# A change to a kernel

A Trainium2 kernel in Tile for eight cores. Each change is traced through the code before it is run; then its result is given, and at the end why.

## The inputs

From the reference program:

~~~python
D_MODEL = 2048
BATCH = 1
SEQ = 512
DEPTH = 1
N_META = 16
EPS = 1e-6
MLA_HEADS = 16
Q_LORA = 512
KV_LORA = 512
QK_NOPE = 128
QK_ROPE = 64
V_HEAD = 128
ROPE_THETA = 10000.0
Q_BLOCK = 128
SSM_WIDTH = 1024
SSM_GROUP = 16
SSM_GROUPS = SSM_WIDTH // SSM_GROUP
SSM_STATE = 64
DT_MIN = 1e-3
DT_MAX = 1e-1
N_BRANCH = 2
D_FF = -(-8 * D_MODEL // (3 * 256)) * 256
OFF_Q = Q_LORA
OFF_KV = OFF_Q + KV_LORA
OFF_KR = OFF_KV + QK_ROPE
OFF_U = OFF_KR + SSM_WIDTH
IN_WIDTH = OFF_U + N_BRANCH * D_MODEL
kernel_name = "hybrid_mla_s5_gated_block"
~~~

The reference program's inputs, by name, type and shape, before any split over the cores:

~~~text
x: bfloat16 [1, 512, 2048]
meta_tokens: bfloat16 [16, 2048]
norm_mix: bfloat16 [1, 2048]
w_in: bfloat16 [1, 2048, 6208]
norm_q: bfloat16 [1, 512]
w_q_up: bfloat16 [1, 512, 3072]
norm_kv: bfloat16 [1, 512]
w_kv_up: bfloat16 [1, 512, 4096]
w_attn_proj: bfloat16 [1, 2048, 2048]
ssm_lambda_re: bfloat16 [1, 64, 64]
ssm_lambda_im: bfloat16 [1, 64, 64]
ssm_log_step: bfloat16 [1, 64]
ssm_b_re: bfloat16 [1, 64, 64, 16]
ssm_b_im: bfloat16 [1, 64, 64, 16]
ssm_c_re: bfloat16 [1, 64, 16, 64]
ssm_c_im: bfloat16 [1, 64, 16, 64]
ssm_d: bfloat16 [1, 64, 16]
w_glu_val: bfloat16 [1, 1024, 2048]
w_glu_gate: bfloat16 [1, 1024, 2048]
w_out: bfloat16 [1, 2048, 2048]
norm_ffn: bfloat16 [1, 2048]
w_ffn_gate: bfloat16 [1, 2048, 5632]
w_ffn_up: bfloat16 [1, 2048, 5632]
w_ffn_down: bfloat16 [1, 5632, 2048]
norm_final: bfloat16 [2048]
~~~

## The kernel

This version passes the check below. Parts that the changes do not touch are left out, as marked.

~~~python
import math
import numpy as np
import concourse.bass as bass
from concourse import mybir
AF = mybir.ActivationFunctionType
ALU = mybir.AluOpType
AX = mybir.AxisListType
BF = mybir.dt.bfloat16
HF = mybir.dt.float16
F32 = mybir.dt.float32
ALL = ("core_a", "core_b", "hbm")
GROUPS = [list(range(8))]
D = 2048
T = 528
NT = 512
NM = 16
EPS = 1e-6
OFF_KR = 1024
OFF_U = 1088
OFF_G = 2112
FF = 704
NC = 132
INV2PI = 0.15915494309189535
TWOPI = 6.283185
MAGIC = 12582912.0
NEG = -1.0e30
# ... lines 27 to 48 left out
class Arena:
    def __init__(self, pool, limit):
        self.pool, self.limit, self.used = pool, limit, []
    def __call__(self, name, shape, dtype, life):
# ... lines 53 to 63 left out
        return self.pool.tile(shape, dtype, name=name, tag=name, offset=off)
def _host_tables():
    half = 32
    freqs = (10000.0 ** (-np.arange(half, dtype=np.float32) / half)).astype(np.float32)
    ang = np.arange(T, dtype=np.float32)[:, None] * freqs[None, :]
    c, s = np.cos(ang).T, np.sin(ang).T
    cos = np.concatenate([c, c, c, c], 0)
    sin = np.concatenate([-s, s, -s, s], 0)
    return np.concatenate([cos, sin], 1).astype(np.float16)
ORDERED = {mybir.EngineType.PE, mybir.EngineType.DVE, mybir.EngineType.Activation, mybir.EngineType.Pool}
def kernel(tc, ins, outs):
    with tc.manual_schedule(engines=ORDERED):
        _body(tc, ins, outs)
def _body(tc, ins, outs):
    nc = tc.nc
    out = outs[0]
    V, S, G, PE = nc.vector, nc.scalar, nc.gpsimd, nc.tensor
    pid = nc.partition_id()
    streams = [0]
    def gather(dst, src, pattern="R p f -> S p R f"):
        streams[0] += 1
        with tc.collective(replica_groups=GROUPS, shared_outs=[dst], sems=1, stream=f"s{streams[0] % 4}") as cc:
            (recv,) = cc.sems
            inc = cc.remote_dma_broadcast_einops(dst, src, remote_sem=recv, repeat=pattern)
            cc.wait_inc(recv, inc, acquire=[dst])
    def after(dma, inst):
        tc.add_manual_dep(dma.ins, inst.ins.name,
                          mybir.DependencyInfo(mybir.DependencyClass.Sync, mybir.DependencyReason.DATA), reason="order of loads")
    with tc.sbuf_pool(name="sb", bufs=1) as pool, tc.psum_pool(name="pp", bufs=1) as pp:
        al = Arena(pool, 207 * 1024)
        def P1(name="ps", dtype=F32, w=512):
            return pp.tile([128, w], dtype, tag="ps", bufs=4, name=name)
        def P2(name="ps2"):
            return pp.tile([128, 1024], F32, tag="ps2", bufs=2, name=name)
# ... lines 98 to 113 left out
        c_eps, c_sc, c_q = cst[:, 0:1], cst[:, 1:2], cst[:, 2:3]
# ... lines 115 to 117 left out
        def load_x(q):
            nc.sync.dma_start(out=xq[q][:], in_=ins["x"][0, :, 512 * q:512 * q + 512].rearrange("(i p) c -> p i c", p=128))
        def load_w(q):
            nc.sync.dma_start(out=wqkv[q][:], in_=w_in[0, 512 * q:512 * q + 512, bass.ds(pid * 128, 128)].rearrange("(k p) c -> p k c", p=128))
# ... lines 122 to 137 left out
        for g2 in range(2):
            nc.sync.dma_start(out=lst[64 * g2:64 * g2 + 64, :], in_=ins["ssm_log_step"][0].rearrange("(j g) -> g j", g=2)[g2:g2 + 1].to_broadcast([64, 4]))
        wu = al("wu", [128, 16, 128], BF, (0, 2))
        def load_u(z):
            nc.sync.dma_start(out=wu[:, 8 * z:8 * z + 8], in_=w_in[0, 1024 * z:1024 * z + 1024, bass.ds(pid * 128 + OFF_U, 128)].rearrange("(k p) c -> p k c", p=128))
# ... lines 143 to 149 left out
        def load_g(b, z):
            return nc.sync.dma_start(out=wg[:, b, 8 * z:8 * z + 8], in_=w_in[0, 1024 * z:1024 * z + 1024, bass.ds(pid * 256 + OFF_G + b * D, 256)].rearrange("(k p) c -> p k c", p=128))
# ... lines 152 to 163 left out
        G.affine_select(out=selm[:], in_=selm[:], compare_op=ALU.is_ge, fill=0.0, base=0, pattern=[[-8, 16]], channel_multiplier=1)
        G.affine_select(out=selm[:], in_=selm[:], compare_op=ALU.is_ge, fill=0.0, base=7, pattern=[[8, 16]], channel_multiplier=-1)
# ... lines 166 to 178 left out
        wqg = []
        def lat_mm(k):
            for c in range(2):
                PE.matmul(lat_ps[:, 512 * c:512 * c + 264], lhsT=wqg[k // 4][:, k % 4, :], rhs=xT[:, k, 264 * c:264 * c + 264],
                          start=(k == 0), stop=(k == 15))
        def square(q, i):
            S.activation(junk[:], xq[q][:, i, :], AF.Square, accum_out=ss[:, i, q:q + 1])
        mylat = al("mylat", [128, T + 76], HF, (0, 1))
# ... lines 187 to 201 left out
        def two(ap):
            return ap.rearrange("p (c n) -> p c n", c=2)
        def tiny(name, w=4):
            return al(name, [128, w], F32, L4)
# ... lines 206 to 212 left out
        def v4(ap, b):
            return ap.rearrange("p (j m) -> p j m", j=4)
        def bc(ap, m):
            return ap.unsqueeze(2).to_broadcast([128, 4, m])
        den, t1, t2, nr = tiny("den"), tiny("t1"), tiny("t2"), tiny("nr")
        df = tiny("df")
        def scale_w(q):
            t = al(f"wqg{q}", [128, 4, 128], HF, (0, 0))
            (V if q == 2 else G).tensor_tensor(t[:], wqkv[q][:], gmb[:, 4 * q:4 * q + 4].unsqueeze(2).to_broadcast([128, 4, 128]), ALU.mult)
            wqg.append(t)
# ... lines 223 to 247 left out
        G.affine_select(out=tri[:], in_=tri[:], compare_op=ALU.is_ge, fill=NEG, base=0,
                        pattern=[[-1, 128]], channel_multiplier=1)
# ... lines 250 to 256 left out
        for k in range(16):
# ... lines 258 to 289 left out
            if kk == 1 or k == 11:
                for i in (3,) if k in (1, 5, 11) else (2,) if k == 9 else ():
                    V.scalar_tensor_tensor(junk2[:], xq[q][:, i, :], 1.0, xq[q][:, i, :], ALU.mult, ALU.mult, accum_out=ss[:, i, q:q + 1])
            if k == 12:
                psm = P1("psm")
                PE.matmul(psm[0:16, 0:1], lhsT=selm[:], rhs=ssm[:, 0:1], start=True, stop=True)
                V.tensor_copy(sst[0:16, 0:1], psm[0:16, 0:1])
            if k == 13:
                V.tensor_reduce(sst[:, 1:5], ss[:], AX.X, ALU.add)
                lnt = al("lnt", [128, 5], F32, (0, 1))
                rbt = al("rbt", [128, 5], F32, (0, 1))
                rb2t = al("rb2t", [128, 5], F32, (0, 3))
                rbp = al("rbp", [128, 2, 5], BF, (0, 1))
                S.activation(lnt[:], sst[:], AF.Ln, bias=c_eps, scale=1.0 / D)
                S.activation(rbt[:], lnt[:], AF.Exp, scale=-0.5)
                S.activation(rb2t[:], lnt[:], AF.Exp, scale=-1.0)
            if k >= 4:
                lat_mm(k - 4)
        V.tensor_copy(rbp[:, 0, :], rbt[:])
        V.tensor_tensor(rbp[:, 1, :], rbt[:], rbp[:, 0, :], ALU.subtract)
        lat_mm(12)
        lat_mm(13)
        lat_mm(14)
        lat_mm(15)
        ebm, eb = P1("ebm"), P1("eb")
        for z in range(2):
            PE.matmul(ebm[:, 0:NM], lhsT=rbp[:, z, 0:1].to_broadcast([128, 128]), rhs=ident[:, 0:NM], start=(z == 0), stop=(z == 1))
        for i in range(4):
            for z in range(2):
                PE.matmul(eb[:, 128 * i:128 * i + 128], lhsT=rbp[:, z, i + 1:i + 2].to_broadcast([128, 128]), rhs=ident[:], start=(z == 0), stop=(z == 1))
        latv = two(lat_ps[:])[:, :, 0:264]
        def hT_on(E, k):
            if E is S:
                S.activation(hT[:, k, :], xT[:, k, :], AF.Copy, scale=gmf[:, k:k + 1])
            else:
                V.tensor_scalar(hT[:, k, :], xT[:, k, :], gmf[:, k:k + 1], None, ALU.mult)
        hT_on(S, 15)
        hT_on(S, 14)
        S.activation(rb[:, 0:NM], ebm[:, 0:NM], AF.Copy)
        S.activation(rb[:, NM:264], eb[:, 0:248], AF.Copy)
        S.activation(rb[:, 264:T], eb[:, 248:512], AF.Copy)
        S.activation(two(latsq[:]), latv, AF.Square)
        hT_on(V, 0)
        hT_on(V, 1)
        hT_on(V, 2)
        wkg = al("wkg", [128, 16, 128], HF, (1, 2))
        V.tensor_tensor(wkg[:, :, 0:64], wkr[:], gmb[:].unsqueeze(2).to_broadcast([128, 16, 64]), ALU.mult)
        V.tensor_copy(wkg[:, :, 96:128], wkg[:, :, 0:32])
        V.tensor_copy(wkg[:, :, 64:96], wkg[:, :, 32:64])
        hT_on(V, 3)
        kr_ps = P1("krps")
        u_ps = P2("ups")
        order = [0, 1, 2, 15, 14, 3, 13, 4, 5, 12, 11, 6, 7, 10, 8, 9]
        def u_mm(n):
            k = order[n]
            for c in range(2):
                PE.matmul(u_ps[:, 512 * c:512 * c + 264], lhsT=wu[:, k, :], rhs=hT[:, k, 264 * c:264 * c + 264],
                          start=(n == 0), stop=(n == 15))
        for n in range(3):
            u_mm(n)
        for k in range(16):
            PE.matmul(kr_ps[:, 0:66], lhsT=wkg[:, k, :], rhs=xT[:, k, bass.ds(pid * 66, 66)], start=(k == 0), stop=(k == 15))
            if k == 5:
                u_mm(3)
            if k == 10:
                u_mm(4)
        ka = al("ka", [64, 66], F32, (1, 3))
        kb = al("kb", [64, 66], F32, (1, 3))
        V.scalar_tensor_tensor(mylat[:, 0:264], lat_ps[:, 0:264], glatf[:, 0:1], rb[:, 0:264], ALU.mult, ALU.mult)
        V.scalar_tensor_tensor(mylat[:, 264:T], lat_ps[:, 512:776], glatf[:, 0:1], rb[:, 264:T], ALU.mult, ALU.mult)
        for k in (4, 5):
            hT_on(V, k)
        V.tensor_tensor(ka[:], kr_ps[0:64, 0:66], ropek[0:64, 0, :], ALU.mult)
        V.tensor_tensor(kb[:], kr_ps[64:128, 0:66], ropek[64:128, 1, :], ALU.mult)
        CH = [(0, 128)] + [(NM + 128 * i, NM + 128 * i + 128) for i in range(4)]
        st_ps = P1("stps")
        for c, (a, b) in enumerate(CH):
            PE.matmul(st_ps[:, c:c + 1], lhsT=latsq[:, a:b], rhs=ones[:, 0:1], start=True, stop=True)
        V.tensor_tensor(ka[:], ka[:], kb[:], ALU.add)
        mst = mylat[:, T:T + 10].bitcast(BF).rearrange("p (c z) -> p c z", z=2)
        V.tensor_copy(mst[:, :, 0], st_ps[:, 0:5])
        V.tensor_tensor(mylat[0:64, T + 10:T + 76], ka[:], rb[0:64, bass.ds(pid * 66, 66)], ALU.mult)
        mylat_i = V.tensor_tensor(mst[:, :, 1], st_ps[:, 0:5], mst[:, :, 0], ALU.subtract)
        lat = al("lat", [128, 8, T + 76], HF, (1, 3))
        gather(lat[:], mylat[:])
        S.activation(mg[:], lm[:], AF.Exp)
        for k in (13, 12, 11, 10, 9):
            hT_on(S, k)
        hT_on(V, 6)
        hT_on(V, 7)
        hT_on(V, 8)
        for n in range(5, 16):
            u_mm(n)
        wqs = al("wqs", [128, 4, 128], BF, (0, 3))
        wqp = al("wqp", [128, 4, 128], BF, (0, 3))
        after(nc.sync.dma_start(out=bre[:], in_=ins["ssm_b_re"][0].rearrange("(j g) n p -> (g n) j p", g=2)), mylat_i)
        after(nc.sync.dma_start(out=bim[:], in_=ins["ssm_b_im"][0].rearrange("(j g) n p -> (g n) j p", g=2)), mylat_i)
        wkv = al("wkv", [128, 4, 512], BF, (1, 3))
        d = nc.sync.dma_start(out=wkv[:], in_=ins["w_kv_up"][0].rearrange("(k p) c -> p k c", p=128))
        after(d, mylat_i)
        for i, n in enumerate(("ssm_c_re", "ssm_c_im")):
            after(nc.sync.dma_start(out=cn[i][:], in_=ins[n][0].rearrange("g p n -> (g p) n").unsqueeze(1).to_broadcast([128, 2, 64])), mylat_i)
        for t in range(4):
            after(nc.sync.dma_start(out=dbf[32 * t:32 * t + 32, :], in_=ins["ssm_d"][0].rearrange("(j g) p -> (g p) j", g=2)), mylat_i)
        after(rope_d(), mylat_i)
        for b, z in ((1, 0), (1, 1)):
            after(load_g(b, z), mylat_i)
        wgu = [al(f"wgu{c}", [128, 4, 2 * FF], BF, ((4, 4, 5, 5)[c], 7)) for c in range(4)]
        def load_ffn(c, dep, parts=(0, 1, 2)):
            t = wgu[c]
            rows = slice(512 * c, 512 * c + 512)
            g_, u_ = ins["w_ffn_gate"][0, rows, :], ins["w_ffn_up"][0, rows, :]
            for n, (o, src) in enumerate(((t[:, :, 0:FF], g_), (t[:, :, FF:FF + 64], u_[:, 640:704]), (t[:, :, FF + 64:2 * FF], u_[:, 0:640]))):
                if n in parts:
                    d = nc.sync.dma_start(out=o, in_=src.rearrange("(k p) c -> p k c", p=128))
                    after(d, dep)
# ... lines 406 to 408 left out
        U = al("U", [128, 4, NC], BF, (2, 4))
        EC = al("EC", [128, 4 * NC], BF, (1, 4))
        ES = al("ES", [128, 4 * NC], BF, (1, 4))
# ... lines 412 to 415 left out
        def s5_tables():
            V.tensor_tensor(v4(tha[:], NC), tau4[:].unsqueeze(2).to_broadcast([128, 4, NC]),
                            cio[:, 0:NC].unsqueeze(1).to_broadcast([128, 4, NC]), ALU.mult)
            for rr, a in ((rnc, 0.25), (rns, 0.0)):
                V.tensor_scalar(rr[:], tha[:], a, MAGIC, ALU.add, ALU.add)
                V.scalar_tensor_tensor(rr[:], rr[:], MAGIC, tha[:], ALU.subtract, ALU.subtract)
            V.tensor_copy(rho[:], v4(mg[:], 7)[:, :, 3:4].to_broadcast([128, 4, NC]))
            V.memset(rho[:, :, 0:1], 0.0)
            V.tensor_tensor(den[:], lr[:], lr[:], ALU.mult)
            V.tensor_tensor(t2[:], li[:], li[:], ALU.mult)
            V.tensor_tensor(den[:], den[:], t2[:], ALU.add)
            V.reciprocal(den[:], den[:])
        def s5_sin():
            S.activation(cs[:], cs[:], AF.Sin, scale=TWOPI)
            S.activation(EC[:], rnc[:], AF.Sin, scale=-TWOPI, bias=c_q)
            S.activation(ES[:], rns[:], AF.Sin, scale=-TWOPI)
            S.preload_act_table_set("natural_log_exp_and_others")
# ... lines 433 to 445 left out
        def s5_b():
            G.tensor_tensor(ar[:], mg[:], cs[:, 0:28], ALU.mult)
            G.tensor_tensor(ai[:], mg[:], cs[:, 28:56], ALU.mult)
            a1r, a1i = v4(ar[:], 7)[:, :, 0], v4(ai[:], 7)[:, :, 0]
            G.tensor_scalar(nr[:], a1r, -1.0, None, ALU.add)
            G.tensor_tensor(t1[:], nr[:], lr[:], ALU.mult)
            G.tensor_tensor(t2[:], a1i, li[:], ALU.mult)
            G.tensor_tensor(cfr[:], t1[:], t2[:], ALU.add)
            G.tensor_tensor(cfr[:], cfr[:], den[:], ALU.mult)
            G.tensor_tensor(t1[:], a1i, lr[:], ALU.mult)
            G.tensor_tensor(t2[:], nr[:], li[:], ALU.mult)
            G.tensor_tensor(cfi[:], t1[:], t2[:], ALU.subtract)
            G.tensor_tensor(cfi[:], cfi[:], den[:], ALU.mult)
            G.tensor_tensor(u1[:], bc(cfr[:], 16), bre[:], ALU.mult)
            G.tensor_tensor(u2[:], bc(cfi[:], 16), bim[:], ALU.mult)
            G.tensor_tensor(u3[:], bc(cfr[:], 16), bim[:], ALU.mult)
            G.tensor_tensor(u4[:], bc(cfi[:], 16), bre[:], ALU.mult)
            G.tensor_tensor(bbr[:], u1[:], u2[:], ALU.subtract)
            G.tensor_tensor(bbi[:], u3[:], u4[:], ALU.add)
            arb = v4(ar[:], 7)[:, :, 4:7].unsqueeze(3).to_broadcast([128, 4, 3, 16])
            aib = v4(ai[:], 7)[:, :, 4:7].unsqueeze(3).to_broadcast([128, 4, 3, 16])
            br3 = bbr[:].unsqueeze(2).to_broadcast([128, 4, 3, 16])
            bi3 = bbi[:].unsqueeze(2).to_broadcast([128, 4, 3, 16])
            G.tensor_tensor(x1[:], arb, br3, ALU.mult)
            G.tensor_tensor(x2[:], aib, bi3, ALU.mult)
            G.tensor_tensor(x3[:], arb, bi3, ALU.mult)
            G.tensor_tensor(x4[:], aib, br3, ALU.mult)
            for g2 in range(2):
                rows, cols = slice(64 * g2, 64 * g2 + 64), slice(16 * g2, 16 * g2 + 16)
                G.tensor_tensor(Wr[rows, :, 0:3, cols], x1[rows], x2[rows], ALU.subtract)
                G.tensor_copy(Wr[rows, :, 3, cols], bbr[rows])
                G.tensor_tensor(Wi[rows, :, 0:3, cols], x3[rows], x4[rows], ALU.add)
                G.tensor_copy(Wi[rows, :, 3, cols], bbi[rows])
        def s5_c():
            arb = v4(ar[:], 7)[:, :, 0:4].unsqueeze(3).to_broadcast([128, 4, 4, 32])
            aib = v4(ai[:], 7)[:, :, 0:4].unsqueeze(3).to_broadcast([128, 4, 4, 32])
            cr4 = ctr[:].unsqueeze(2).to_broadcast([128, 4, 4, 32])
            ci4 = cti[:].unsqueeze(2).to_broadcast([128, 4, 4, 32])
            G.tensor_copy(df[:], dbf[:])
            G.tensor_tensor(y1[:], arb, cr4, ALU.mult)
            G.tensor_tensor(y2[:], aib, ci4, ALU.mult)
            G.tensor_tensor(y3[:], arb, ci4, ALU.mult)
            G.tensor_tensor(y4[:], aib, cr4, ALU.mult)
            G.tensor_tensor(Vr[:], y1[:], y2[:], ALU.add)
            G.tensor_tensor(Vi[:], y3[:], y4[:], ALU.subtract)
        def s5_dd():
            for j in range(4):
                V.tensor_scalar(dd[:, j, :], ident[:], df[:, j:j + 1], None, ALU.mult)
        def s5_ct():
            for i, ct in enumerate((ctr, cti)):
                tp = P1("ctp", BF, 1024)
                PE.transpose(tp[:, 0:128], cn[i][:].rearrange("p a n -> p (a n)"), ident[:])
                for g2 in range(2):
                    rows = slice(64 * g2, 64 * g2 + 64)
                    V.tensor_scalar(ct[rows, :, 16 * g2:16 * g2 + 16],
                                    tp[rows, 0:128].rearrange("p (j c) -> p j c", j=4)[:, :, 16 * g2:16 * g2 + 16],
                                    1.0 if i == 0 else -1.0, None, ALU.mult)
        def s5_wt():
            for i, w in enumerate((Wr, Wi)):
                tp = P1("wtp", BF, 1024)
                for j in range(4):
                    PE.transpose(tp[:, 128 * j:128 * j + 128], w[:, j, 0:4, :].rearrange("p i c -> p (i c)"), ident[:])
                S.activation(Wt[:, i].rearrange("p j c -> p (j c)"), tp[:, 0:512], AF.Copy)
        mpsl = []
        def s5_mt_mm():
            mps = P1("mps")
            mpsl.append(mps)
            PE.matmul(mps[:], lhsT=ident[:], rhs=dd[:].rearrange("p j c -> p (j c)"), start=True, stop=False)
            for j in range(4):
                for t in range(4):
                    o = mps[:, 128 * j + 32 * t:128 * j + 32 * t + 32]
                    PE.matmul(o, lhsT=Wr[:, j, 3 - t:7 - t, :], rhs=ctr[:, j, :], start=False, stop=False)
                    PE.matmul(o, lhsT=Wi[:, j, 3 - t:7 - t, :], rhs=cti[:, j, :], start=False, stop=(j == 3 and t == 3))
        dd = al("dd", [128, 4, 128], BF, (1, 4))
        def s5_mt():
            S.activation(Mt[:].rearrange("p j c -> p (j c)"), mpsl[0][:], AF.Copy)
        LS = (3, 4)
        wrb, wib = al("wrb", [128, T], BF, LS), al("wib", [128, T], BF, LS)
# ... lines 524 to 527 left out
        def s5_inject():
            for i, dst in enumerate((wrb, wib)):
                ps = P2("wps2")
                for j in range(4):
                    o = 512 * (j // 2) + NC * (j % 2)
                    PE.matmul(ps[:, o:o + NC], lhsT=Wt[:, i, j, :], rhs=U[:, j, :], start=True, stop=True)
                S.activation(two(dst[:]), two(ps[:])[:, :, 0:264], AF.Copy)
        def scan_a():
            V.tensor_tensor(sa[:], wrb[:], EC[:], ALU.mult)
            V.tensor_tensor(sb[:], wib[:], ES[:], ALU.mult)
            G.tensor_tensor(sc[:], wib[:], EC[:], ALU.mult)
            G.tensor_tensor(sd[:], wrb[:], ES[:], ALU.mult)
            V.tensor_tensor(wr2[:], sa[:], sb[:], ALU.add)
            G.tensor_tensor(wi2[:], sc[:], sd[:], ALU.subtract)
        def scan_b(i):
            rf_ = rho[:].rearrange("p j c -> p (j c)")
            V.tensor_tensor_scan((wrb, wib)[i][:], rf_, (wr2, wi2)[i][:], 0.0, ALU.mult, ALU.add)
        def scan_c():
            V.tensor_tensor(sa[:], wrb[:], EC[:], ALU.mult)
            V.tensor_tensor(sb[:], wib[:], ES[:], ALU.mult)
            G.tensor_tensor(sc[:], wrb[:], ES[:], ALU.mult)
            G.tensor_tensor(sd[:], wib[:], EC[:], ALU.mult)
            V.tensor_tensor(Xr[:].rearrange("p j c -> p (j c)"), sa[:], sb[:], ALU.subtract)
        def scan_d():
            V.tensor_tensor(Xi[:].rearrange("p j c -> p (j c)"), sc[:], sd[:], ALU.add)
# ... lines 553 to 555 left out
        def s5_y():
            y_ps = P1("yps")
            for j in range(4):
                o = y_ps[:, 128 * j:128 * j + 128]
                PE.matmul(o, lhsT=Mt[:, j, :], rhs=U[:, j, 4:NC], start=True, stop=False)
                PE.matmul(o, lhsT=Vr[:, j].rearrange("p t c -> p (t c)"), rhs=Xr[:, j, 3:NC - 1], start=False, stop=False)
                PE.matmul(o, lhsT=Vi[:, j].rearrange("p t c -> p (t c)"), rhs=Xi[:, j, 3:NC - 1], start=False, stop=True)
            return y_ps
        def s5_out(y_ps):
            S.activation(gy[:], y_ps[:], AF.Gelu_apprx_tanh)
            for j in range(4):
                for t in range(4):
                    E = (G, V, S, V)[t]
                    r = (E.copy if E is S else E.tensor_copy)(yT[32 * j:32 * j + 32, :].rearrange("p (c t) -> p c t", t=4)[:, :, t],
                                      gy[32 * t:32 * t + 32, 128 * j:128 * j + 128])
            gather(yag[:], yT[:])
            return r
        zg = al("zg", [128, 4, NT], BF, (2, 5))
        gate_ps = {}
        gate_n = []
        def gate(n):
            bj, part_ = divmod(n, 2)
            b, j = divmod(bj, 2)
            if part_ == 0:
                gate_ps[bj] = P1("gps")
            ps = gate_ps[bj]
            for k in range(8 * part_, 8 * part_ + 8):
                PE.matmul(ps[:], lhsT=wg[:, b, k, 128 * j:128 * j + 128], rhs=hT[:, k, NM:T], start=(k == 0), stop=(k == 15))
        def gate_out(bj):
            gate_n.append(V.tensor_tensor(zg[:, bj, :], gate_ps[bj][:], rb[:, NM:T], ALU.mult))
# ... lines 586 to 590 left out
        SS = al("SS", [128, 2, 5], F32, (3, 3))
# ... lines 592 to 595 left out
        VT = CH
        def up_q(lhs):
            ps = P1("qps")
            for k in range(4):
                PE.matmul(ps[:], lhsT=lhs(k), rhs=lat[:, k, NM:T], start=(k == 0), stop=(k == 3))
            return ps
        def up_k(h):
            ps = P2("kps")
            for k in range(4):
                for c in range(2):
                    PE.matmul(ps[:, 512 * c:512 * c + 264], lhsT=wkv[:, k, 256 * h:256 * h + 128],
                              rhs=lat[:, 4 + k, 264 * c:264 * c + 264], start=(k == 0), stop=(k == 3))
            V.tensor_tensor(two(kn[:, h, :]), two(ps[:])[:, :, 0:264], two(rkv[:]), ALU.mult)
        wv = wkv[:].rearrange("p k (h c) -> p k h c", h=2)
        def up_v(i):
            a, b = VT[i]
            n = NM if i == 0 else 128
            ps = P1("vps")
            for k in range(4):
                PE.matmul(ps[:, 0:256], lhsT=lat[:, 4 + k, a:b], rhs=wv[:, k, :, 128:256], start=(k == 0), stop=(k == 3))
            S.activation(vv[0:n, i, :], ps[0:n, 0:256], AF.Copy, scale=rv[0:n, i:i + 1])
        s5_tables()
        s5_sin()
        gate(0)
        gate(1)
        ps_q0 = up_q(lambda k: wq[:, k, 0:128])
        ps_q1 = up_q(lambda k: wq[:, k, 192:320])
        latst = lat[:, :, T:T + 10].bitcast(BF)
        for g in range(2):
            V.tensor_reduce(SS[:, g, :], latst[:, 4 * g:4 * g + 4].rearrange("p r (c z) -> p c r z", z=2), AX.XY, ALU.add)
        V.tensor_tensor(SS[:], SS[:], rb2t[:].unsqueeze(1).to_broadcast([128, 2, 5]), ALU.mult)
        V.tensor_tensor(two(uT[:]), two(u_ps[:])[:, :, 0:264], two(rb[:]), ALU.mult)
        s5_b()
        def s5_u():
          for j in range(4):
            for t in range(4):
                (S.copy if t < 3 else G.tensor_copy)(U[32 * t:32 * t + 32, j, :], uT[32 * j:32 * j + 32, :].rearrange("p (c t) -> p c t", t=4)[:, :, t])
        S.activation(SS[:], SS[:], AF.Ln, bias=c_eps, scale=1.0 / 512)
        S.activation(rqt[:], SS[:, 0, :], AF.Exp, scale=-0.5, bias=c_sc)
        S.activation(rkt[:], SS[:, 1, :], AF.Exp, scale=-0.5)
        S.activation(rv[:], SS[:, 1, :], AF.Exp, scale=-0.5)
        qs_ps = P1("qsps")
        for i in range(4):
            PE.matmul(qs_ps[:, 128 * i:128 * i + 128], lhsT=rqt[:, i + 1:i + 2].to_broadcast([128, 128]), rhs=identh[:], start=True, stop=True)
        ks_ps = P2("ksps")
        for i in range(4):
            PE.matmul(ks_ps[:, 128 * i:128 * i + 128], lhsT=rkt[:, i + 1:i + 2].to_broadcast([128, 128]), rhs=identh[:], start=True, stop=True)
        PE.matmul(ks_ps[:, 512:512 + NM], lhsT=rkt[:, 0:1].to_broadcast([128, 128]), rhs=identh[:, 0:NM], start=True, stop=True)
        S.activation(rq[:], qs_ps[:], AF.Copy)
        S.activation(rkv[:, NM:T], ks_ps[:, 0:512], AF.Copy)
        S.activation(rkv[:, 0:NM], ks_ps[:, 512:512 + NM], AF.Copy)
        src5 = wq[:].rearrange("p k (h c) -> p k h c", h=2)
        dst5 = wqs[:].rearrange("p k (h c) -> p k h c", h=2)
        V.tensor_copy(wqp[:].rearrange("p k (h c) -> p k h c", h=2), src5[:, :, :, 128:192])
        V.tensor_copy(dst5[:, :, :, 0:32], src5[:, :, :, 160:192])
        V.tensor_copy(dst5[:, :, :, 32:64], src5[:, :, :, 128:160])
        V.tensor_copy(krope[0:64], lat[0:64, :, T + 10:T + 76])
        V.tensor_copy(krope[64:128], lat[0:64, :, T + 10:T + 76])
        s5_ct()
        V.tensor_tensor(qn[:, 0, :], ps_q0[:], rq[:], ALU.mult)
        up_k(0)
        V.tensor_tensor(qn[:, 1, :], ps_q1[:], rq[:], ALU.mult)
        V.tensor_tensor(cq[:], rope[:, 0, :], rq[:], ALU.mult)
        qa = al("qa", [128, NT], HF, (3, 3))
        qb = al("qb", [128, NT], HF, (3, 3))
        ps_a = up_q(lambda k: wqp[:, k, :])
        V.tensor_tensor(qa[:], ps_a[:], cq[:], ALU.mult)
        V.tensor_tensor(sq[:], rope[:, 1, :], rq[:], ALU.mult)
        ps_b = up_q(lambda k: wqs[:, k, :])
        V.tensor_tensor(qb[:], ps_b[:], sq[:], ALU.mult)
        V.tensor_tensor(qr[0:64, 0, :], qa[0:64, :], qb[0:64, :], ALU.add)
        V.tensor_tensor(qr[64:128, 1, :], qa[64:128, :], qb[64:128, :], ALU.add)
        s5_u()
        for i in range(5):
            up_v(i)
        s5_c()
        attn = [al(f"attn{h}", [128, 8, NT], BF, (3, 5)) for h in range(2)]
        PT = [al(f"PT{h}", [128, 5, NT], BF, (3, 4)) for h in range(2)]
        Pts = {}
        def score(t):
            h, i = divmod(t, 4)
            W = 144 + 128 * i
            nb = i + 2
            sps = P2("sps")
            qsl = slice(128 * i, 128 * i + 128)
            for a, b in [(0, min(W, 512)), (512, W)]:
                if a >= b:
                    continue
                PE.matmul(sps[:, a:b], lhsT=qn[:, h, qsl], rhs=kn[:, h, a:b], start=True, stop=False)
                PE.matmul(sps[:, a:b], lhsT=qr[:, h, qsl], rhs=krf[:, a:b], start=False, stop=False)
                m0 = 16 + 128 * i
                x, y = max(a, m0), b
                PE.matmul(sps[:, x:y], lhsT=ident[:], rhs=tri[:, x - m0:y - m0], start=False, stop=True)
            Pt = al(f"P{t}", [128, W], BF, (3, 4))
            mx = al(f"mx{h}{i}", [128, 1], F32, (3, 4))
            V.tensor_reduce(mx[:], sps[:, 0:W], AX.X, ALU.max, negate=True)
            sm = al(f"sm{h}{i}", [128, 1], F32, (3, 4))
            S.activation(Pt[:, 0:W], sps[:, 0:W], AF.Exp, bias=mx[:, 0:1], accum_out=sm[:, 0:1])
            Pts[t] = (Pt, sm, W)
        def norm(t):
            Pt, sm, W = Pts[t]
            V.reciprocal(sm[:], sm[:])
            return V.tensor_scalar(Pt[:, 0:W], Pt[:, 0:W], sm[:, 0:1], None, ALU.mult)
        def trans(t, E="S"):
# ... lines 700 to 711 left out
        def pv(h, E="S"):
            ops = P1("ops")
            for b in range(5):
                q0 = 128 * max(b - 1, 0)
                PE.matmul(ops[:, q0:NT], lhsT=vv[:, b, 128 * h:128 * h + 128], rhs=PT[h][:, b, q0:NT], start=(b == 0), stop=(b == 4))
            mine = al(f"attnm{h}", [128, NT], BF, (3, 4))
            r = S.activation(mine[:], ops[:], AF.Copy) if E == "S" else V.tensor_copy(mine[:], ops[:])
            gather(attn[h][:], mine[:])
            return r
        wproj = al("wproj", [128, 16, 256], BF, (1, 5))
        d = nc.sync.dma_start(out=wproj[:], in_=ins["w_attn_proj"][0].rearrange("(k p) c -> p k c", p=128))
        after(d, mylat_i)
        wglu = al("wglu", [128, 2, 8, 256], BF, (1, 5))
        for b, n in enumerate(("w_glu_val", "w_glu_gate")):
            d = nc.sync.dma_start(out=wglu[:, b], in_=ins[n][0].rearrange("(k p) c -> p k c", p=128))
            after(d, mylat_i)
        wout = al("wout", [128, 16, 256], BF, (1, 6))
        d = nc.sync.dma_start(out=wout[:], in_=ins["w_out"][0].rearrange("(k p) c -> p k c", p=128))
        after(d, mylat_i)
        xo = al("xo", [128, 4, 256], BF, (1, 6))
        d = nc.sync.dma_start(out=xo[:], in_=ins["x"][0, :, bass.ds(pid * 256, 256)].rearrange("(i p) c -> p i c", p=128))
        after(d, mylat_i)
        gffn = al("gffn", [128, 2], BF, (1, 6))
        nc.sync.dma_start(out=gffn[:], in_=ins["norm_ffn"][0, :].rearrange("(k p) -> p k", p=128))
        gfin = al("gfin", [128, 256], BF, (1, 9))
        nc.sync.dma_start(out=gfin[:], in_=ins["norm_final"][:].unsqueeze(0).to_broadcast([128, 256]))
        gate_out(0)
        score(0)
        s5_wt()
        score(1)
        gate(2)
        norm(0)
# ... lines 744 to 793 left out
        HT = NT // 2
        def ht(s):
            return slice(HT * s, HT * s + HT)
        def jj(ap):
            return ap.rearrange("p (j t) -> p j t", j=2)
        mix = [[al(f"mix{s}{j}", [128, 8, HT], BF, (5, 6)) for j in range(2)] for s in range(2)]
        def proj(s, js=(0, 1), hs=(0, 1), pss=None):
            pss = pss or {j: P1("aps") for j in js}
            for h in hs:
                for j in js:
                    for r in range(8):
                        PE.matmul(pss[j][:, 0:HT], lhsT=wproj[:, 2 * r + h, 128 * j:128 * j + 128],
                                  rhs=attn[h][:, r, ht(s)], start=(h == 0 and r == 0), stop=(h == 1 and r == 7))
            return pss
        glu_i = []
        def glu(s):
            pss = []
            for b in (1, 0):
                ps = P1(f"glu{b}")
                for j in range(2):
                    for r in range(8):
                        PE.matmul(ps[:, HT * j:HT * j + HT], lhsT=wglu[:, b, r, 128 * j:128 * j + 128],
                                  rhs=yag[:, r, ht(s)], start=(r == 0), stop=(r == 7))
                pss.append(ps)
            gps, vps = pss
            tg = al(f"tg{s}", [128, NT], BF, (5, 5))
            glu_i.append(S.activation(tg[:], gps[:], AF.Tanh, scale=0.5))
            V.scalar_tensor_tensor(jj(tg[:]), jj(tg[:]), 1.0, tz[:, 2:4, ht(s)], ALU.add, ALU.mult)
            return tg, vps
        so = [al(f"so{s}", [128, NT], BF, (5, 5)) for s in range(2)]
        mm = [al(f"mm{s}", [128, NT], BF, (5, 5)) for s in range(2)]
        def side(s, tg, vps):
            V.tensor_tensor(so[s][:], tg[:], vps[:], ALU.mult)
        def mixout(s, j, aps):
            c = slice(HT * j, HT * j + HT)
            V.tensor_tensor(mm[s][:, c], aps[j][:, 0:HT], tz[:, j, ht(s)], ALU.mult)
            r = V.tensor_tensor(mm[s][:, c], mm[s][:, c], so[s][:, c], ALU.add)
            gather(mix[s][j][:], mm[s][:, c])
            return r
# ... lines 833 to 837 left out
        def oproj(s, between=None):
            ps = P1("hps")
            for j in range(2):
                if j == 1 and between:
                    between()
                for kk in range(16):
                    m, r = divmod(kk, 8)
                    k = 2 * r + m
                    PE.matmul(ps[:, HT * j:HT * j + HT], lhsT=wout[:, k, 128 * j:128 * j + 128], rhs=mix[s][m][:, r, :],
                              start=(kk == 0), stop=(kk == 15))
                    if kk == 0:
                        for i in range(2):
                            PE.matmul(ps[:, HT * j + 128 * i:HT * j + 128 * i + 128], lhsT=xo[:, 2 * s + i, 128 * j:128 * j + 128],
                                      rhs=ident[:], start=False, stop=False)
            hm = al(f"hm{s}", [128, 2, HT], BF, (6, 6))
            sq2 = al(f"sq2{s}", [128, 2, HT], BF, (6, 6))
            for j in range(2):
                V.tensor_scalar(hm[:, j, :], ps[:, HT * j:HT * j + HT], gffnf[:, j:j + 1], None, ALU.mult)
            S.activation(sq2[:].rearrange("p j t -> p (j t)"), ps[:], AF.Square)
            gather(h2ag[s][:].rearrange("p r j t -> p r (j t)"), hm[:].rearrange("p j t -> p (j t)"))
            S.activation(h2[s][:].rearrange("p j t -> p (j t)"), ps[:], AF.Copy)
            return sq2
        def stats2(s, sq2):
            s2ps = P1("s2ps")
            for j in range(2):
                PE.matmul(s2ps[:, 0:HT], lhsT=ones[:], rhs=sq2[:, j, :], start=(j == 0), stop=(j == 1))
            mp2 = al(f"mp2{s}", [1, 2 * HT], BF, (6, 6))
            V.tensor_copy(mp2[:, 0:HT], s2ps[0:1, 0:HT])
            V.tensor_tensor(mp2[:, HT:2 * HT], s2ps[0:1, 0:HT], mp2[:, 0:HT], ALU.subtract)
            gather(part2[s][:], mp2[:], "R p f -> S (R p) f")
        rff = [al(f"rff{s}", [128, HT], F32, (6, 7)) for s in range(2)]
        def rstd2(s):
            rps = P2("rps")
            for a in range(2):
                PE.matmul(rps[:, 0:HT], lhsT=ones[0:8, :], rhs=part2[s][:, HT * a:HT * a + HT], start=(a == 0), stop=(a == 1))
            S.activation(rff[s][:], rps[:, 0:HT], AF.Ln, bias=c_eps, scale=1.0 / D)
            S.activation(rff[s][:], rff[s][:], AF.Exp, scale=-0.5)
        a0 = proj(0, hs=(0,))
        g0 = glu(0)
        load_ffn(2, glu_i[0])
        side(0, *g0)
        proj(0, hs=(1,), pss=a0)
        mixout(0, 0, a0)
        mixout(0, 1, a0)
        g1 = glu(1)
        load_ffn(3, glu_i[1], (0,))
        side(1, *g1)
        a1 = proj(1, (0,))
        mixout(1, 0, a1)
        a1 = proj(1, (1,))
        load_ffn(3, mixout(1, 1, a1), (1, 2))
        q0 = oproj(0)
        q1 = oproj(1, lambda: stats2(0, q0))
        ffag = {}
        def ffmm(ps, c, s, width=128):
            for r in range(8):
                for j in range(2):
                    k = 2 * r + j
                    PE.matmul(ps, lhsT=wgu[k // 4][:, k % 4, c:c + 128], rhs=h2ag[s][:, r, j, :], start=(k == 0), stop=(k == 15))
        def ffn_mm(n, s):
            ps = P1("fps")
            if n == 5:
                ffmm(ps[:, 0:HT], 640, s)
            else:
                ffmm(ps[:, 0:HT], 128 * n, s)
                ffmm(ps[:, HT:NT], 768 + 128 * n, s)
            return ps
        SLOT = {0: ("a", 0), 1: ("a", 1), 2: ("b", 0), 3: ("b", 1), 4: ("c", 0)}
# ... lines 906 to 935 left out
        def merge5(s):
            t, m = ffag[(5, s)]
            for two_ in range(2):
                G.tensor_copy(m[64 * two_:64 * two_ + 64], t[:].rearrange("p (r two) t -> p two r t", two=2)[:, two_])
# ... lines 940 to 972 left out
        def down_mm(i, o, c0, w):
            s, tt = divmod(i, 2)
            tsl = slice(128 * tt, 128 * tt + 128)
            for n in (0, 1, 2, 3):
                name, slot = SLOT[n]
                for r in range(8):
                    PE.matmul(o, lhsT=ffag[(name, s)][:, r, slot, tsl], rhs=wd[n][:, r, c0:c0 + w], start=(n == 0 and r == 0), stop=False)
                if n == 0:
                    for j in range(c0 // 128, (c0 + w) // 128):
                        PE.matmul(o[:, 128 * j - c0:128 * j - c0 + 128], lhsT=h2[s][:, j, tsl], rhs=ident[:], start=False, stop=False)
            for r in range(4):
                PE.matmul(o, lhsT=ffag[(5, s)][1][:, r, tsl], rhs=wd[5][:, r, c0:c0 + w], start=False, stop=False)
            for r in range(8):
                PE.matmul(o, lhsT=ffag[("c", s)][:, r, 0, tsl], rhs=wd[4][:, r, c0:c0 + w], start=False, stop=(r == 7))
        def down(i):
            ps = P1("dps")
            o = ps[:, 0:256]
            down_mm(i, o, 0, 256)
            mo = al(f"mo{i}", [128, 258], BF, (8, 9))
            s3 = al(f"s3{i}", [128, 1], F32, (8, 9))
            jk = al(f"jk{i}", [128, 256], BF, (8, 9))
            S.activation(jk[:], o, AF.Square, accum_out=s3[:, 0:1])
            V.tensor_tensor(mo[:, 0:256], o, gfin[:], ALU.mult)
            V.tensor_copy(mo[:, 256:257], s3[:, 0:1])
            V.tensor_tensor(mo[:, 257:258], s3[:, 0:1], mo[:, 256:257], ALU.subtract)
            fin = al(f"fin{i}", [128, 8, 258], BF, (8, 9))
            gather(fin[:], mo[:])
            return fin
        def down_split(i, between):
            fs = []
            s3 = al(f"s3{i}", [128, 3], F32, (8, 9))
            for h in range(2):
                ps = P1("dps")
                o = ps[:, 0:128]
                down_mm(i, o, 128 * h, 128)
                mo = al(f"mo{i}{h}", [128, 128 + 2 * h], BF, (8, 9))
                jk = al(f"jk{i}{h}", [128, 128], BF, (8, 9))
                S.activation(jk[:], o, AF.Square, accum_out=s3[:, h:h + 1])
                V.tensor_tensor(mo[:, 0:128], o, gfin[:, 128 * h:128 * h + 128], ALU.mult)
                if h == 1:
                    V.tensor_tensor(s3[:, 2:3], s3[:, 0:1], s3[:, 1:2], ALU.add)
                    V.tensor_copy(mo[:, 128:129], s3[:, 2:3])
                    V.tensor_tensor(mo[:, 129:130], s3[:, 2:3], mo[:, 128:129], ALU.subtract)
                fin = al(f"fin{i}{h}", [128, 8, 128 + 2 * h], BF, (8, 9))
                gather(fin[:], mo[:])
                fs.append(fin)
                if h == 0:
                    between()
            return fs
        def tail(i, fin):
            tsl = slice(128 * i, 128 * i + 128)
            rs = al(f"rs{i}", [128, 1], F32, (8, 9))
            split = isinstance(fin, list)
            stats = fin[1][:, :, 128:130] if split else fin[:, :, 256:258]
            V.tensor_reduce(rs[:], stats, AX.XY, ALU.add)
            S.activation(rs[:], rs[:], AF.Ln, bias=c_eps, scale=1.0 / D)
            S.activation(rs[:], rs[:], AF.Exp, scale=-0.5)
            ot = al(f"ot{i}", [128, 8, 256], BF, (8, 9))
            of = ot[:].rearrange("p r c -> p (r c)")
            def scale(E, dst, src):
                if E is V:
                    V.tensor_scalar(dst, src, rs[:, 0:1], None, ALU.mult)
                else:
                    S.activation(dst, src, AF.Copy, scale=rs[:, 0:1])
            for a, b, E in ((0, 3, V), (6, 8, S), (3, 6, V)):
                if split:
                    for h in range(2):
                        scale(E, ot[:, a:b, 128 * h:128 * h + 128], fin[h][:, a:b, 0:128])
                else:
                    scale(E, ot[:, a:b, :], fin[:, a:b, 0:256])
                nc.sync.dma_start(out=out[0, tsl, 256 * a:256 * b], in_=of[:, 256 * a:256 * b])
        fins = []
        for i in range(3):
            fins.append(down(i))
            if i >= 1:
                tail(i - 1, fins[i - 1])
        tail(3, down_split(3, lambda: tail(2, fins[2])))
~~~

## The check

Each version is built for the chip and then run in the instruction-level simulator with its race detector on. The run must end, and the outputs must be finite and agree with the reference within bounds. A version can fail by a data race, a semaphore race, a deadlock, NaN or inf, wrong values, a read of memory that it has not written, or a refusal by the build. The simulator fills memory that was never written with NaN and refuses most reads of bytes that still belong to an earlier tile. Tile gives a tile its slot at its first write; tiles of one tag take their slots in the order in which the code first writes them, while other ready work may be reordered; a deadlock over slots is found when the kernel is built.

## Change 1, to the kernel above

~~~diff
--- before.py
+++ after.py
@@ -303,8 +303,9 @@
                 S.activation(lnt[:], sst[:], AF.Ln, bias=c_eps, scale=1.0 / D)
                 S.activation(rbt[:], lnt[:], AF.Exp, scale=-0.5)
                 S.activation(rb2t[:], lnt[:], AF.Exp, scale=-1.0)
-            if k >= 4:
-                lat_mm(k - 4)
+            for n in {12: (), 13: (8, 9), 14: (10,), 15: (11,)}.get(k, (k - 4,)):
+                if n >= 0:
+                    lat_mm(n)
         V.tensor_copy(rbp[:, 0, :], rbt[:])
         V.tensor_tensor(rbp[:, 1, :], rbt[:], rbp[:, 0, :], ALU.subtract)
         lat_mm(12)
@@ -323,8 +324,8 @@
                 S.activation(hT[:, k, :], xT[:, k, :], AF.Copy, scale=gmf[:, k:k + 1])
             else:
                 V.tensor_scalar(hT[:, k, :], xT[:, k, :], gmf[:, k:k + 1], None, ALU.mult)
-        hT_on(S, 15)
-        hT_on(S, 14)
+        hT_on(S, 3)
+        hT_on(S, 4)
         S.activation(rb[:, 0:NM], ebm[:, 0:NM], AF.Copy)
         S.activation(rb[:, NM:264], eb[:, 0:248], AF.Copy)
         S.activation(rb[:, 264:T], eb[:, 248:512], AF.Copy)
@@ -336,28 +337,28 @@
         V.tensor_tensor(wkg[:, :, 0:64], wkr[:], gmb[:].unsqueeze(2).to_broadcast([128, 16, 64]), ALU.mult)
         V.tensor_copy(wkg[:, :, 96:128], wkg[:, :, 0:32])
         V.tensor_copy(wkg[:, :, 64:96], wkg[:, :, 32:64])
-        hT_on(V, 3)
+        hT_on(V, 5)
         kr_ps = P1("krps")
         u_ps = P2("ups")
-        order = [0, 1, 2, 15, 14, 3, 13, 4, 5, 12, 11, 6, 7, 10, 8, 9]
+        order = [0, 1, 2, 3, 4, 5, 8, 6, 7, 9, 10, 15, 14, 11, 13, 12]
         def u_mm(n):
             k = order[n]
             for c in range(2):
                 PE.matmul(u_ps[:, 512 * c:512 * c + 264], lhsT=wu[:, k, :], rhs=hT[:, k, 264 * c:264 * c + 264],
                           start=(n == 0), stop=(n == 15))
-        for n in range(3):
+        for n in range(5):
             u_mm(n)
         for k in range(16):
             PE.matmul(kr_ps[:, 0:66], lhsT=wkg[:, k, :], rhs=xT[:, k, bass.ds(pid * 66, 66)], start=(k == 0), stop=(k == 15))
             if k == 5:
-                u_mm(3)
+                u_mm(5)
             if k == 10:
-                u_mm(4)
+                u_mm(6)
         ka = al("ka", [64, 66], F32, (1, 3))
         kb = al("kb", [64, 66], F32, (1, 3))
         V.scalar_tensor_tensor(mylat[:, 0:264], lat_ps[:, 0:264], glatf[:, 0:1], rb[:, 0:264], ALU.mult, ALU.mult)
         V.scalar_tensor_tensor(mylat[:, 264:T], lat_ps[:, 512:776], glatf[:, 0:1], rb[:, 264:T], ALU.mult, ALU.mult)
-        for k in (4, 5):
+        for k in (6, 7):
             hT_on(V, k)
         V.tensor_tensor(ka[:], kr_ps[0:64, 0:66], ropek[0:64, 0, :], ALU.mult)
         V.tensor_tensor(kb[:], kr_ps[64:128, 0:66], ropek[64:128, 1, :], ALU.mult)
@@ -366,19 +367,17 @@
         for c, (a, b) in enumerate(CH):
             PE.matmul(st_ps[:, c:c + 1], lhsT=latsq[:, a:b], rhs=ones[:, 0:1], start=True, stop=True)
         V.tensor_tensor(ka[:], ka[:], kb[:], ALU.add)
-        mst = mylat[:, T:T + 10].bitcast(BF).rearrange("p (c z) -> p c z", z=2)
-        V.tensor_copy(mst[:, :, 0], st_ps[:, 0:5])
         V.tensor_tensor(mylat[0:64, T + 10:T + 76], ka[:], rb[0:64, bass.ds(pid * 66, 66)], ALU.mult)
-        mylat_i = V.tensor_tensor(mst[:, :, 1], st_ps[:, 0:5], mst[:, :, 0], ALU.subtract)
+        mylat_i = V.tensor_copy(mylat[:, T:T + 10].bitcast(F32), st_ps[:, 0:5])
         lat = al("lat", [128, 8, T + 76], HF, (1, 3))
         gather(lat[:], mylat[:])
         S.activation(mg[:], lm[:], AF.Exp)
-        for k in (13, 12, 11, 10, 9):
+        for k in (8, 9, 10, 11, 12):
             hT_on(S, k)
-        hT_on(V, 6)
-        hT_on(V, 7)
-        hT_on(V, 8)
-        for n in range(5, 16):
+        hT_on(V, 15)
+        hT_on(V, 14)
+        hT_on(V, 13)
+        for n in range(7, 16):
             u_mm(n)
         wqs = al("wqs", [128, 4, 128], BF, (0, 3))
         wqp = al("wqp", [128, 4, 128], BF, (0, 3))
@@ -497,9 +496,9 @@
                 PE.transpose(tp[:, 0:128], cn[i][:].rearrange("p a n -> p (a n)"), ident[:])
                 for g2 in range(2):
                     rows = slice(64 * g2, 64 * g2 + 64)
-                    V.tensor_scalar(ct[rows, :, 16 * g2:16 * g2 + 16],
-                                    tp[rows, 0:128].rearrange("p (j c) -> p j c", j=4)[:, :, 16 * g2:16 * g2 + 16],
-                                    1.0 if i == 0 else -1.0, None, ALU.mult)
+                    S.activation(ct[rows, :, 16 * g2:16 * g2 + 16],
+                                 tp[rows, 0:128].rearrange("p (j c) -> p j c", j=4)[:, :, 16 * g2:16 * g2 + 16],
+                                 AF.Copy, scale=1.0 if i == 0 else -1.0)
         def s5_wt():
             for i, w in enumerate((Wr, Wi)):
                 tp = P1("wtp", BF, 1024)
@@ -620,9 +619,9 @@
         gate(1)
         ps_q0 = up_q(lambda k: wq[:, k, 0:128])
         ps_q1 = up_q(lambda k: wq[:, k, 192:320])
-        latst = lat[:, :, T:T + 10].bitcast(BF)
+        latst = lat[:, :, T:T + 10].bitcast(F32)
         for g in range(2):
-            V.tensor_reduce(SS[:, g, :], latst[:, 4 * g:4 * g + 4].rearrange("p r (c z) -> p c r z", z=2), AX.XY, ALU.add)
+            V.tensor_reduce(SS[:, g, :], latst[:, 4 * g:4 * g + 4].rearrange("p r c -> p c r"), AX.X, ALU.add)
         V.tensor_tensor(SS[:], SS[:], rb2t[:].unsqueeze(1).to_broadcast([128, 2, 5]), ALU.mult)
         V.tensor_tensor(two(uT[:]), two(u_ps[:])[:, :, 0:264], two(rb[:]), ALU.mult)
         s5_b()
@@ -651,7 +650,6 @@
         V.tensor_copy(dst5[:, :, :, 32:64], src5[:, :, :, 128:160])
         V.tensor_copy(krope[0:64], lat[0:64, :, T + 10:T + 76])
         V.tensor_copy(krope[64:128], lat[0:64, :, T + 10:T + 76])
-        s5_ct()
         V.tensor_tensor(qn[:, 0, :], ps_q0[:], rq[:], ALU.mult)
         up_k(0)
         V.tensor_tensor(qn[:, 1, :], ps_q1[:], rq[:], ALU.mult)
@@ -661,6 +659,7 @@
         ps_a = up_q(lambda k: wqp[:, k, :])
         V.tensor_tensor(qa[:], ps_a[:], cq[:], ALU.mult)
         V.tensor_tensor(sq[:], rope[:, 1, :], rq[:], ALU.mult)
+        s5_ct()
         ps_b = up_q(lambda k: wqs[:, k, :])
         V.tensor_tensor(qb[:], ps_b[:], sq[:], ALU.mult)
         V.tensor_tensor(qr[0:64, 0, :], qa[0:64, :], qb[0:64, :], ALU.add)
@@ -732,9 +731,11 @@
         d = nc.sync.dma_start(out=xo[:], in_=ins["x"][0, :, bass.ds(pid * 256, 256)].rearrange("(i p) c -> p i c", p=128))
         after(d, mylat_i)
         gffn = al("gffn", [128, 2], BF, (1, 6))
-        nc.sync.dma_start(out=gffn[:], in_=ins["norm_ffn"][0, :].rearrange("(k p) -> p k", p=128))
+        d = nc.sync.dma_start(out=gffn[:], in_=ins["norm_ffn"][0, :].rearrange("(k p) -> p k", p=128))
+        after(d, mylat_i)
         gfin = al("gfin", [128, 256], BF, (1, 9))
-        nc.sync.dma_start(out=gfin[:], in_=ins["norm_final"][:].unsqueeze(0).to_broadcast([128, 256]))
+        d = nc.sync.dma_start(out=gfin[:], in_=ins["norm_final"][:].unsqueeze(0).to_broadcast([128, 256]))
+        after(d, mylat_i)
         gate_out(0)
         score(0)
         s5_wt()
@@ -874,18 +875,18 @@
             S.activation(rff[s][:], rff[s][:], AF.Exp, scale=-0.5)
         a0 = proj(0, hs=(0,))
         g0 = glu(0)
-        load_ffn(2, glu_i[0])
+        load_ffn(2, gate_n[3])
+        load_ffn(3, glu_i[0])
         side(0, *g0)
         proj(0, hs=(1,), pss=a0)
         mixout(0, 0, a0)
         mixout(0, 1, a0)
         g1 = glu(1)
-        load_ffn(3, glu_i[1], (0,))
         side(1, *g1)
         a1 = proj(1, (0,))
         mixout(1, 0, a1)
         a1 = proj(1, (1,))
-        load_ffn(3, mixout(1, 1, a1), (1, 2))
+        mixout(1, 1, a1)
         q0 = oproj(0)
         q1 = oproj(1, lambda: stats2(0, q0))
         ffag = {}
@@ -989,31 +990,23 @@
             o = ps[:, 0:256]
             down_mm(i, o, 0, 256)
             mo = al(f"mo{i}", [128, 258], BF, (8, 9))
-            s3 = al(f"s3{i}", [128, 1], F32, (8, 9))
             jk = al(f"jk{i}", [128, 256], BF, (8, 9))
-            S.activation(jk[:], o, AF.Square, accum_out=s3[:, 0:1])
+            S.activation(jk[:], o, AF.Square, accum_out=mo[:, 256:258].bitcast(F32))
             V.tensor_tensor(mo[:, 0:256], o, gfin[:], ALU.mult)
-            V.tensor_copy(mo[:, 256:257], s3[:, 0:1])
-            V.tensor_tensor(mo[:, 257:258], s3[:, 0:1], mo[:, 256:257], ALU.subtract)
             fin = al(f"fin{i}", [128, 8, 258], BF, (8, 9))
             gather(fin[:], mo[:])
             return fin
         def down_split(i, between):
             fs = []
-            s3 = al(f"s3{i}", [128, 3], F32, (8, 9))
             for h in range(2):
                 ps = P1("dps")
                 o = ps[:, 0:128]
                 down_mm(i, o, 128 * h, 128)
-                mo = al(f"mo{i}{h}", [128, 128 + 2 * h], BF, (8, 9))
+                mo = al(f"mo{i}{h}", [128, 130], BF, (8, 9))
                 jk = al(f"jk{i}{h}", [128, 128], BF, (8, 9))
-                S.activation(jk[:], o, AF.Square, accum_out=s3[:, h:h + 1])
+                S.activation(jk[:], o, AF.Square, accum_out=mo[:, 128:130].bitcast(F32))
                 V.tensor_tensor(mo[:, 0:128], o, gfin[:, 128 * h:128 * h + 128], ALU.mult)
-                if h == 1:
-                    V.tensor_tensor(s3[:, 2:3], s3[:, 0:1], s3[:, 1:2], ALU.add)
-                    V.tensor_copy(mo[:, 128:129], s3[:, 2:3])
-                    V.tensor_tensor(mo[:, 129:130], s3[:, 2:3], mo[:, 128:129], ALU.subtract)
-                fin = al(f"fin{i}{h}", [128, 8, 128 + 2 * h], BF, (8, 9))
+                fin = al(f"fin{i}{h}", [128, 8, 130], BF, (8, 9))
                 gather(fin[:], mo[:])
                 fs.append(fin)
                 if h == 0:
@@ -1023,24 +1016,31 @@
             tsl = slice(128 * i, 128 * i + 128)
             rs = al(f"rs{i}", [128, 1], F32, (8, 9))
             split = isinstance(fin, list)
+            bias = c_eps
+            if split:
+                pre = al(f"pre{i}", [128, 1], F32, (8, 9))
+                V.tensor_reduce(pre[:], fin[0][:, :, 128:130].bitcast(F32).rearrange("p r z -> p (r z)"), AX.X, ALU.add)
+                V.tensor_scalar(pre[:], pre[:], 1.0 / D, EPS, ALU.mult, ALU.add)
+                bias = pre[:, 0:1]
             stats = fin[1][:, :, 128:130] if split else fin[:, :, 256:258]
-            V.tensor_reduce(rs[:], stats, AX.XY, ALU.add)
-            S.activation(rs[:], rs[:], AF.Ln, bias=c_eps, scale=1.0 / D)
+            V.tensor_reduce(rs[:], stats.bitcast(F32).rearrange("p r z -> p (r z)"), AX.X, ALU.add)
+            S.activation(rs[:], rs[:], AF.Ln, bias=bias, scale=1.0 / D)
             S.activation(rs[:], rs[:], AF.Exp, scale=-0.5)
             ot = al(f"ot{i}", [128, 8, 256], BF, (8, 9))
             of = ot[:].rearrange("p r c -> p (r c)")
             def scale(E, dst, src):
-                if E is V:
-                    V.tensor_scalar(dst, src, rs[:, 0:1], None, ALU.mult)
+                if E is S:
+                    S.activation(dst, src, AF.Copy, scale=rs[:, 0:1])
                 else:
-                    S.activation(dst, src, AF.Copy, scale=rs[:, 0:1])
-            for a, b, E in ((0, 3, V), (6, 8, S), (3, 6, V)):
+                    E.tensor_scalar(dst, src, rs[:, 0:1], None, ALU.mult)
+            for a, b, E in ((0, 3, V), (5, 7, S), (3, 5, V), (7, 8, G)) if split else ((0, 3, V), (6, 8, S), (3, 6, V)):
                 if split:
                     for h in range(2):
                         scale(E, ot[:, a:b, 128 * h:128 * h + 128], fin[h][:, a:b, 0:128])
                 else:
                     scale(E, ot[:, a:b, :], fin[:, a:b, 0:256])
-                nc.sync.dma_start(out=out[0, tsl, 256 * a:256 * b], in_=of[:, 256 * a:256 * b])
+                Q = nc.scalar if split and E is S else nc.sync
+                Q.dma_start(out=out[0, tsl, 256 * a:256 * b], in_=of[:, 256 * a:256 * b])
         fins = []
         for i in range(3):
             fins.append(down(i))
~~~

### Trace

1. The hunks, in the diff's order.
 - `lat_mm` schedule: the trip-to-n map inside `for k in range(16)`. Touches `lat_ps`, `wqg`, `xT`.
 - `hT_on` on S: chunks 3, 4 replace 15, 14. On V: 5 replaces 3.
 - `order` is rewritten. `u_mm` calls become 0 to 4 before the kr loop, 5 and 6 inside it, 7 to 15 after the gather. Touches `hT`, `wu`, `u_ps`.
 - V takes 6, 7; after the gather S takes 8 to 12 and V takes 15, 14, 13.
 - Latent statistics travel as one fp32 in `mylat[:, T:T + 10]`, not a bf16 pair; `latst` and its reduction follow.
 - `s5_ct` evacuates on S and moves behind `ps_a`.
 - `gffn` and `gfin` loads get `after(d, mylat_i)`.
 - `load_ffn(2)` depends on `gate_n[3]`, `load_ffn(3)` on `glu_i[0]`.
 - `down`, `down_split`, `tail`: fp32 sums inside `mo`, a `pre` tile used as a bias, a G slice, and one store issued from `nc.scalar`.

2. `lat_mm`. Trips k = 0 to 3 give n = -4 to -1, stopped by `if n >= 0`. Trips 4 to 11 give 0 to 7. Trip 12 gives nothing, 13 gives 8 and 9, 14 gives 10, 15 gives 11. The tail issues 12 to 15. All sixteen run once in ascending order, so `start=(k == 0)` is first and `stop=(k == 15)` last. Each call comes at the same trip as before or one later, so no producer of `wqg` or `xT` has been overtaken.

3. Is `order` a permutation? The list 0, 1, 2, 3, 4, 5, 8, 6, 7, 9, 10, 15, 14, 11, 13, 12 holds sixteen distinct values. The `hT_on` calls now cover S: 3, 4, 8, 9, 10, 11, 12 and V: 0, 1, 2, 5, 6, 7, 15, 14, 13, which is also every chunk once. Coverage is complete; the position of each read against its write remains to be traced.

4. The reads in code order. `for n in range(5)` reads chunks 0, 1, 2, 3, 4. Chunks 0, 1, 2 come from `hT_on(V, 0)` to `hT_on(V, 2)`, chunks 3 and 4 from `hT_on(S, 3)` and `hT_on(S, 4)`, all written above. In the kr loop at k == 5, `u_mm(5)` has `k = order[5]` = 5, written by `hT_on(V, 5)` just before `kr_ps` is made. At k == 10, `u_mm(6)` has `k = order[6]` = 8.

5. Who writes `hT[:, 8, :]` before that matmul? The only call for chunk 8 is in `for k in (8, 9, 10, 11, 12): hT_on(S, k)`, which stands after the kr loop, after `gather(lat[:], mylat[:])` and after `S.activation(mg[:], lm[:], AF.Exp)`. Could a left-out line write it earlier? `hT_on` is defined below the omitted part of the `k` loop, and the passing code wrote all sixteen chunks through printed `hT_on` calls (15, 14, 0, 1, 2, 3, 4, 5, 13 to 9, 6, 7, 8), so its chunk 8 came from the later `hT_on(V, 8)`. There the in-loop reads were `order[3]` = 15 and `order[4]` = 14, both written beforehand. No printed line writes chunk 8 ahead of the new read.

6. Could the scheduler place the S write ahead of the PE read? Dependencies are recorded as instructions are traced: at the time of `u_mm(6)` there is no write of those bytes, so no read-after-write edge exists. The later `hT_on(S, 8)` writes bytes that the matmul reads and therefore gets a write-after-read edge: it waits for the matmul. PE is also in `ORDERED`. The read precedes the write on every schedule. The `hT` tile itself already has its slot through earlier chunks, so the build has no missing allocation to complain about.

7. What the read returns: 528 columns of 2-byte data on 128 partitions, taken as `rhs` in two matmuls of 264 columns. The bytes are either NaN fill or remains of an earlier tile in the arena; both are reads of data this tile never wrote. If the read were not refused, they would accumulate into `u_ps`, hence `uT` and the scan, on every core.

8. The rest of the order: n = 7 and 8 read chunks 6 and 7, n = 9 to 15 read 9, 10, 15, 14, 11, 13, 12, all after their `hT_on` calls. Only n = 6 is misplaced.

9. fp32 statistics: T = 528 HF elements is 1056 bytes, and a row of 604 is 1208 bytes, both multiples of 4. Ten HF become five fp32, matching `st_ps[:, 0:5]`. `latst[:, 4 * g:4 * g + 4]` is [128, 4, 5]; viewed as `p c r` and reduced over X it gives [128, 5] for `SS[:, g, :]`. Shapes agree.

10. `s5_ct`: ScalarE may read bf16 from PSUM, and the outputs `ctr`, `cti` are in SBUF. It still precedes `s5_c`, the first printed reader. `gps` stays live until `gate_out(0)`, while `qs_ps` is released after `rq` and the q banks after `qn`, leaving room for `ps_a` and the two `ctp` tiles.

11. `down` and `tail`: `mo[:, 256:258]` starts at byte 512 of 516, `mo[:, 128:130]` at 256 of 260; aligned. In the split form `Ln(rs / D + pre)` with `pre = sum0 / D + EPS` equals the intended total. The G slice 7 to 8 works on SBUF only. Slices 0-3, 3-5, 5-7, 7-8 cover all eight ranks. The store on `nc.scalar` is a plain DMA.

12. `load_ffn`: each part of chunks 2 and 3 still loads once. `gate_n[3]` depends on left-out lines for its fourth `gate_out`; nothing printed contradicts it.

13. Weighing: step 5 is certain on every schedule and occurs early, before any reworked tail code. The forecast is a read of the unwritten `hT[:, 8, :]` by `u_mm(6)`.

Verdict before the run: it reads memory that it has not written, or goes out of bounds (chance of passing: 4 in 100).

### Result

The version read memory that it had not written, or went out of bounds.

~~~text
concourse.bass_interp.WorkerFailure: Worker process crashed during simulation: 1 (exit code 1), 2 (exit code 1), 3 (exit code 1), 4 (exit code 1), 5 (exit code 1), 6 (exit code 1), 7 (exit code 1), 8 (exit code 1)
Worker 1 raised RuntimeError: Attempt to read data for sbuf tensor hT_192 (id: 41) accessed memory that's potentially conflicting with
- xq2_131 (line 64, id: 15)
(The other workers' errors are in this exception's `raised`, and on stderr.)
~~~

## Why change 1 failed

Another version passed the same check. Against the failing version (the hunks that bear on the fault; 4 others are left out):

~~~diff
--- before.py
+++ after.py
@@ -346,6 +346,7 @@
             for c in range(2):
                 PE.matmul(u_ps[:, 512 * c:512 * c + 264], lhsT=wu[:, k, :], rhs=hT[:, k, 264 * c:264 * c + 264],
                           start=(n == 0), stop=(n == 15))
+        hT_on(S, 8)
         for n in range(5):
             u_mm(n)
         for k in range(16):
@@ -367,12 +368,14 @@
         for c, (a, b) in enumerate(CH):
             PE.matmul(st_ps[:, c:c + 1], lhsT=latsq[:, a:b], rhs=ones[:, 0:1], start=True, stop=True)
         V.tensor_tensor(ka[:], ka[:], kb[:], ALU.add)
+        mst = mylat[:, T:T + 10].bitcast(BF).rearrange("p (c z) -> p c z", z=2)
+        V.tensor_copy(mst[:, :, 0], st_ps[:, 0:5])
         V.tensor_tensor(mylat[0:64, T + 10:T + 76], ka[:], rb[0:64, bass.ds(pid * 66, 66)], ALU.mult)
-        mylat_i = V.tensor_copy(mylat[:, T:T + 10].bitcast(F32), st_ps[:, 0:5])
+        mylat_i = V.tensor_tensor(mst[:, :, 1], st_ps[:, 0:5], mst[:, :, 0], ALU.subtract)
         lat = al("lat", [128, 8, T + 76], HF, (1, 3))
         gather(lat[:], mylat[:])
         S.activation(mg[:], lm[:], AF.Exp)
-        for k in (8, 9, 10, 11, 12):
+        for k in (9, 10, 11, 12):
             hT_on(S, k)
         hT_on(V, 15)
         hT_on(V, 14)
~~~

`u_mm(6)`, issued at `if k == 10` inside the kr loop, has `k = order[6]` = 8 and takes `hT[:, 8, :]` as `rhs`. The only printed call that fills chunk 8 stood after the gather, in `for k in (8, 9, 10, 11, 12): hT_on(S, k)`. When the matmul was recorded no writer existed, so no edge could make it wait; the later ScalarE write could only be ordered behind it. The bytes of chunk 8 therefore still belonged to the tile that held that space before: the message names `hT` as the tile read and `xq2` as the earlier owner. The message gives no instruction, but `u_mm(6)` is the only printed read of `hT` that stands above its chunk's write, and of the `hT` writes shown the repair moves only that one.

The rule, most reads of bytes still owned by an earlier tile are refused, comes from the checker and the message. The repair adds `hT_on(S, 8)` before `for n in range(5)` and drops 8 from the later loop. The read now has a producer to wait for, which is a cure. The kernel before the change was protected because its in-loop reads were `order[3]` = 15 and `order[4]` = 14, both written earlier.

A chip would be harmed (not run): the matmul would multiply `xq` leftovers into `u_ps`, from which `uT` and the scan follow. The code settles the order of read and write; that the leftovers are those of `xq2` comes from the message.

The trace in hindsight. The forecast was right. Steps 4 to 6 decided it: `order[6]` = 8, the sole writer of chunk 8 below the loop, and no edge from a later write. The result closes step 7's choice between "NaN fill or remains of an earlier tile": the remains were those of `xq2`. Step 12 rested on a left-out fourth `gate_out`; step 10's count of free banks relied on releases not fully traced. Step 9's and step 11's fp32 views were built but not reached by this run, so the result says nothing on their values; for `mylat` the passing version returns to bf16 pairs. The passing version keeps the new `order`; the hunks shown do not tell whether it keeps the S evacuation in `s5_ct` or the split `tail`.

To carry over. When a change reorders a consumption list and the list of producers separately, match each index read inside a loop to a write that stands above it in the code, not merely to a write somewhere.
